# A change to a kernel

A Trainium2 kernel in raw Bass. Each change is traced through the code before it is run; then its result is given, and at the end why.

## The inputs

From the reference program:

~~~python
D_MODEL = 1024
BATCH = 1
SEQ = 1024
DEPTH = 1
ATT_HEADS = 8
ATT_HEAD_DIM = 64
ATT_WIDTH = ATT_HEADS * ATT_HEAD_DIM
Q_BLOCK = 128
FORGET_BIAS_CENTER = 2.0
GM_GROUPS = 4
GM_GROUP_DIM = 128
GM_WIDTH = GM_GROUPS * GM_GROUP_DIM
GM_CHUNK = 128
PEER_HEADS = 8
PEER_KEY_DIM = 256
PEER_HALF = PEER_KEY_DIM // 2
N_KEYS = 128
N_EXPERTS = N_KEYS * N_KEYS
PEER_TOPK = 16
PEER_TOK_BLOCK = 128
IN_COLS = 3 * ATT_WIDTH + ATT_HEADS + 2 * GM_WIDTH + 2 * D_MODEL
SPLIT_POINTS = (ATT_WIDTH, 2 * ATT_WIDTH, 3 * ATT_WIDTH, 3 * ATT_WIDTH + ATT_HEADS,
                3 * ATT_WIDTH + ATT_HEADS + 2 * GM_WIDTH,
                3 * ATT_WIDTH + ATT_HEADS + 2 * GM_WIDTH + D_MODEL)
EPS = 1e-6
kernel_name = "fox_gmlp_peer_adaln_hybrid"
_drawn_inputs = setup_inputs
def setup_inputs(seed: int = 0) -> dict:
    key = jax.random.key(seed)
    ks = jax.random.split(key, 20)
    nrm = jax.random.normal
    L, D = DEPTH, D_MODEL
    return {
        "x": nrm(ks[0], (BATCH, SEQ, D), jnp.float32),
        "c": nrm(ks[1], (BATCH, D), jnp.float32),
        "w_mod": nrm(ks[2], (L, D, 6 * D), jnp.float32) * (0.5 * D ** -0.5),
        "b_mod": nrm(ks[3], (L, 6 * D), jnp.float32) * 0.02,
        "norm1_g": 1.0 + 0.05 * nrm(ks[4], (L, D), jnp.float32),
        "w_in": nrm(ks[5], (L, D, IN_COLS), jnp.float32) * D ** -0.5,
        "b_forget": FORGET_BIAS_CENTER + 0.5 * nrm(ks[6], (L, ATT_HEADS), jnp.float32),
        "ln_v_g": 1.0 + 0.05 * nrm(ks[7], (L, GM_WIDTH), jnp.float32),
        "w_spatial": nrm(ks[8], (L, GM_GROUPS, GM_CHUNK, GM_CHUNK), jnp.float32) * GM_CHUNK ** -0.5,
        "b_spatial": 1.0 + 0.1 * nrm(ks[9], (L, GM_GROUPS, GM_CHUNK), jnp.float32),
        "w_branch_a": nrm(ks[10], (L, ATT_WIDTH, D), jnp.float32) * ATT_WIDTH ** -0.5,
        "w_branch_b": nrm(ks[11], (L, GM_WIDTH, D), jnp.float32) * GM_WIDTH ** -0.5,
        "w_out": nrm(ks[12], (L, D, D), jnp.float32) * D ** -0.5,
        "norm2_g": 1.0 + 0.05 * nrm(ks[13], (L, D), jnp.float32),
        "w_query": nrm(ks[14], (L, D, PEER_HEADS * PEER_KEY_DIM), jnp.float32) * D ** -0.5,
        "sub_keys": nrm(ks[15], (L, PEER_HEADS, 2, N_KEYS, PEER_HALF), jnp.float32) * PEER_HALF ** -0.5,
        "expert_u": nrm(ks[16], (L, N_EXPERTS, D), jnp.float32) * D ** -0.5,
        "expert_v": nrm(ks[17], (L, N_EXPERTS, D), jnp.float32) * PEER_HEADS ** -0.5,
        "final_g": 1.0 + 0.05 * nrm(ks[18], (D,), jnp.float32),
    }
def setup_inputs(seed=0):
    import zlib
    import numpy as np
    out = dict(_drawn_inputs(seed))
    spreads = {}
    factors = {'b_mod': 3.358,
     'norm1_g': 4.522,
     'b_forget': 2.716,
     'ln_v_g': 8.0,
     'b_spatial': 4.318,
     'norm2_g': 14.066}
    for name, (base, spread) in spreads.items():
        noise = np.random.default_rng([zlib.crc32(name.encode()), seed]).standard_normal(out[name].shape)
        drawn = base * np.exp(spread * noise) if base else spread * noise
        out[name] = __import__('jax').numpy.asarray(drawn.astype(out[name].dtype))
    for name, factor in factors.items():
        out[name] = (out[name] * factor).astype(out[name].dtype)
    return out
~~~

## The kernel

This version passes the check below. Parts that the changes do not touch are left out, as marked.

~~~python
from contextlib import ExitStack
import concourse.bass as bass
from concourse import mybir
F32 = mybir.dt.float32
F32R = mybir.dt.float32r
BF16 = mybir.dt.bfloat16
F16 = mybir.dt.float16
U32 = mybir.dt.uint32
ALU = mybir.AluOpType
ACT = mybir.ActivationFunctionType
AX = mybir.AxisListType
P = 128
D = 1024
SEQ = 1024
KD = D // P
TT = SEQ // P
HALF = 512
NH, DH = 8, 64
AW = NH * DH
GG, GD = 4, 128
GW = GG * GD
PH, TOPK, NKEYS = 8, 16, 128
# ... lines 23 to 25 left out
CW = 256
# ... lines 27 to 31 left out
DENSE = SEQ - GATHERED * P
HD = DENSE // 2
# ... lines 34 to 39 left out
class Core:
    def __init__(self, nc, ctx):
        self.nc, self.ctx, self.kept = nc, ctx, KEEP
        self.early, self.early_sems = ExitStack(), []
        self.second, self.second_sems = ExitStack(), []
        self.psum = ctx.enter_context(nc.psum_tensor("psum", [P, 8, HALF], F32))
        self.bank = [self.psum[:, n, :] for n in range(8)]
# ... lines 47 to 74 left out
    def at(self, name, kb, shape, dt=F32):
# ... lines 76 to 79 left out
    if n - start == 1:
        yield start
    else:
        with eng.Fori(start, n) as i:
            yield i
class Halves:
# ... lines 86 to 91 stand in the diff
    def __init__(self, core, tag, raw, hi, lo, cw=CW, free=4, lasting=False):
        self.FREE = free
        self.raw = [core.at(f"{tag}_raw{s}", raw[s], [P, KD, cw]) for s in range(2)]
        self.halves = [Halves(core, f"{tag}_w{s}", hi[s], lo[s], [P, KD, cw]) for s in range(2)]
        self.loaded = core.sems(f"{tag}_loaded", 2, lasting)
        self.hi_done = core.sems(f"{tag}_hi_done", 2, lasting)
        self.lo_done = core.sems(f"{tag}_lo_done", 2, lasting)
        self.products = core.sem(f"{tag}_products", lasting)
        self.evicted = core.sem(f"{tag}_evicted", lasting)
    def load(self, sp, s, i, parts, ahead=False):
# ... lines 102 to 104 left out
        for k, src in parts:
            n = src.shape[0] // P
            sp.dma_start(self.raw[s][:, k:k + n, :], src.rearrange("(k p) n -> p k n", p=P)).then_inc(self.loaded[s], 16)
    def split_hi(self, nc, act, s, i, unit, parts=1):
        act.wait_ge(self.loaded[s], (i + 1) * 16 * parts)
        act.wait_ge(self.products, unit + 1)
        nc.scalar.activation(self.halves[s].hi[:], self.raw[s][:], ACT.Copy).then_inc(self.hi_done[s], 1)
    def split_lo(self, unit_of, eng, s, i, unit):
        eng.wait_ge(self.hi_done[s], i + 2)
        eng.wait_ge(self.products, unit + 1)
        unit_of.tensor_tensor(self.halves[s].lo[:], self.raw[s][:], self.halves[s].hi[:].bitcast(F32),
# ... lines 116 to 121 left out
    def channels_unit(self, nc, pe, bank, s, nb, x, half, unit, kbs=range(KD), xk=0):
        self.unit(nc, pe, bank[:], unit, [
            (w[:, k, nb * P:(nb + 1) * P], v[:, k + xk, half * HALF:(half + 1) * HALF])
            for w, v in passes(self.halves[s], x) for k in kbs])
    def tokens_unit(self, nc, pe, bank, s, x, t, unit):
        self.unit(nc, pe, bank[:, 0:CW], unit, [
            (v[:, k, t * P:(t + 1) * P], w[:, k, :]) for w, v in passes(self.halves[s], x) for k in range(KD)])
    def unit(self, nc, pe, out, unit, operands):
        pe.wait_ge(self.evicted, unit + 1)
        for n, (lhsT, rhs) in enumerate(operands):
            last = nc.tensor.matmul(out, lhsT, rhs, start=n == 0, stop=n == len(operands) - 1)
        last.then_inc(self.products, 1)
def split(nc, hi, lo, src):
    nc.vector.tensor_copy(hi, src)
    nc.vector.drain()
    return nc.vector.tensor_tensor(lo, src, hi.bitcast(F32), ALU.subtract)
def finish_mod(nc, dve, t, columns, a, b, g, first, end, scale, shift):
    cols = slice(first * KD, end * KD)
# ... lines 140 to 145 left out
class Norm:
    def __init__(self, core, tag, xs, kb_xn, kb_squares, kb_tmp, kb_sums):
        self.xs, self.xn = xs, core.at(f"{tag}_xn", kb_xn, [P, TT, D])
        self.squares = core.at(f"{tag}_squares", kb_squares, [P, D])
        self.tmp = [core.at(f"{tag}_tmp{k}", kb_tmp + 2 * k, [P, HALF]) for k in range(4)]
        self.ss, self.root, self.rstd = (core.at(f"{tag}_s{k}", kb_sums + k / 8, [P, TT]) for k in range(3))
        self.ss_done, self.ms_done, self.root_done, self.xn_done, self.turned, self.affine, self.halved, self.saved = (
            core.sem(f"{tag}_{n}") for n in ("ss_done", "ms_done", "root_done", "xn_done", "turned", "affine", "halved", "saved"))
# ... lines 154 to 171 left out
class Begin:
    def __init__(self, nc, core, t, ring, sk, w_query, sub_keys, h):
        self.nc, self.core, self.t, self.ring, self.sk, self.w_query, self.sub_keys, self.h = nc, core, t, ring, sk, w_query, sub_keys, h
        self.sk_t = core.at("rt_sk_t", 144, [P, 2 * PH, NKEYS])
        self.sk_in, self.sk_turned, self.sc_copied = (core.sem(f"rt_{n}", RETRIEVE) for n in ("sk_in", "sk_turned", "sc_copied"))
    def sync(self, sp):
        self.ring.load(sp, 0, 0, [(0, self.w_query[0, :, 0:CW])], ahead=True)
# ... lines 179 to 194 left out
    def split_hi(self, act):
        for s in range(2):
            act.sem_inc(self.ring.hi_done[s], 1)
        act.sem_inc(self.ring.evicted, 2)
# ... lines 199 to 206 left out
class Middle:
    U = 8
    NC = D // CW
    def __init__(self, nc, core, t, x, w_a, w_b, w_out, y, yb_hi, yb_lo, m, h2, x2_dram, begin):
        self.nc, self.core, self.t, self.begin = nc, core, t, begin
        self.x, self.w_a, self.w_b, self.w_out, self.x2_dram = x, w_a, w_b, w_out, x2_dram
# ... lines 213 to 220 stand in the diff
        self.xs = [core.at(f"ro_xs{k}", 64 + 4 * k, [P, D]) for k in range(3)]
        self.xn = [core.at(f"ro_xn{k}", 76 + 4 * k, [P, D]) for k in range(2)]
        self.g1, self.scaled, self.squares = (core.at(f"ro_{n}", 84 + 4 * k, [P, D]) for k, n in enumerate(("g1", "scaled", "squares")))
        self.tmp = [core.at(f"ro_tmp{k}", 184 + 4 * k, [P, KD, P]) for k in range(2)]
        self.ss, self.root, self.rstd = (core.at(f"ro_s{k}", 192 + k / 8, [P, TT]) for k in range(3))
        self.loaded, self.hi_done, self.lo_done = core.sems("mg_loaded", 2), core.sem("mg_hi_done"), core.sem("mg_lo_done")
        self.products, self.evicted = core.sem("mg_products"), core.sem("mg_evicted")
        self.gate_in, self.gate_used = core.sems("mg_gate_in", 2), core.sem("mg_gate_used")
        self.out_loaded, self.out_hi = core.sems("ro_loaded", 2), core.sem("ro_hi")
        self.first_out_lo, self.next_out_lo = core.sem("ro_first_lo"), core.sem("ro_next_lo")
        self.out_products, self.tile_read, self.g_in = core.sem("ro_products"), core.sem("ro_tile_read"), core.sem("ro_g_in")
        self.x_in, self.x2_stored = core.sems("ro_x_in", 3), core.sems("ro_x2_stored", 3)
# ... lines 233 to 240 stand in the diff
            sp.wait_ge(self.hi_done, c - 1)
            sp.wait_ge(self.lo_done, c - 1)
        for n, w in enumerate((self.w_a, self.w_b)):
            sp.dma_start(self.raw[c % 2][:, 4 * n:4 * n + 4, :], w[0, :, cols].rearrange("(k p) n -> p k n", p=P)).then_inc(
                self.loaded[c % 2], 16)
    def load_gates(self, sp, c, b):
        n = 2 * c + b
        if n >= 2:
            sp.wait_ge(self.gate_used, 2 * (n - 1))
        sp.dma_start(self.gate[b][:], self.gates[c * CW + b * P:c * CW + (b + 1) * P]).then_inc(self.gate_in[b], 16)
    def load_out(self, sp, c):
        if c < 2:
            sp.wait_ge(self.hi_done, c + 3)
            sp.wait_ge(self.lo_done, c + 3)
# ... lines 255 to 261 stand in the diff
        if tile >= 3:
            sp.wait_ge(self.x2_stored[k], tile // 3 * 16)
            sp.wait_ge(self.xn_done, tile - 2)
        sp.dma_start(self.xs[k][:], self.x[tile * P:(tile + 1) * P, :]).then_inc(self.x_in[k], 16)
    def sync(self, sp):
        for c in range(1, self.NC):
# ... lines 268 to 270 left out
                self.load_gates(sp, c, b)
        self.load_out(sp, 0)
        self.load_out(sp, 1)
        sp.wait_ge(self.products, self.U * self.NC)
        sp.dma_start(self.g1[:], self.t.gate_rows[0:1, :].to_broadcast([P, D])).then_inc(self.g_in, 16)
        for tile in range(3):
# ... lines 277 to 283 stand in the diff
            sp.wait_ge(self.x2_done, tile + 1)
            sp.dma_start(self.x2_dram[tile * P:(tile + 1) * P, :], self.xs[k][:]).then_inc(self.x2_stored[k], 16)
            if 1 <= tile <= TT - 3:
                self.load_x(sp, tile + 2)
    def sync_end(self, sp):
        for k in range(3):
            sp.wait_ge(self.x2_stored[k], len(range(k, TT, 3)) * 16)
    def split_hi(self, act, c):
        act.wait_ge(self.loaded[c % 2], (c // 2 + 1) * 32)
        if c >= 2:
            act.wait_ge(self.products, self.U * (c - 1))
        self.nc.scalar.activation(self.halves[c % 2].hi[:], self.raw[c % 2][:], ACT.Copy).then_inc(self.hi_done, 1)
    def split_lo(self, eng, unit_of, c):
        eng.wait_ge(self.hi_done, c + 1)
        if c >= 2:
            eng.wait_ge(self.products, self.U * (c - 1))
        unit_of.tensor_tensor(self.halves[c % 2].lo[:], self.raw[c % 2][:], self.halves[c % 2].hi[:].bitcast(F32),
                              ALU.subtract).then_inc(self.lo_done, 1)
    def split_out_hi(self, act, c):
        act.wait_ge(self.out_loaded[c % 2], (c // 2 + 1) * 16)
        act.wait_ge(self.products, self.U * (3 if c == 0 else 4))
        self.nc.scalar.activation(self.out_halves[c].hi[:], self.raw[c % 2][:], ACT.Copy).then_inc(self.out_hi, 1)
    def split_out_lo(self, eng, unit_of, c):
        eng.wait_ge(self.out_hi, c + 1)
        unit_of.tensor_tensor(self.out_halves[c].lo[:], self.raw[c % 2][:], self.out_halves[c].hi[:].bitcast(F32),
# ... lines 309 to 311 left out
    def scalar(self, act):
        nc, t = self.nc, self.t
        for c in range(2, self.NC):
            self.split_hi(act, c)
        for c in range(self.NC):
# ... lines 317 to 344 left out
    def vector(self, dve):
        nc = self.nc
        for n in range(self.U * self.NC):
            c, j = n // self.U, n % self.U
            b, half, side = j // 4, j // 2 % 2, j % 2
            to, k = slice(half * HALF, (half + 1) * HALF), 2 * (j // 2 % 2)
            dve.wait_ge(self.products, n + 1)
            dve.wait_ge(self.gate_in[b], (c + 1) * 16)
            nc.vector.tensor_tensor(self.part[k + side][:], self.core.bank[j % 4], self.gate[b][:, side, to],
# ... lines 354 to 363 stand in the diff
            ps = self.core.psum[:, 2 * (tile % 2):2 * (tile % 2) + 2, :].rearrange("p b n -> p (b n)")
            dve.wait_ge(self.out_products, self.tile_end[tile])
            nc.vector.tensor_tensor(self.scaled[:], ps, self.g1[:], ALU.mult).then_inc(self.tile_read, 1)
            dve.drain()
            dve.wait_ge(self.x_in[tile % 3], (tile // 3 + 1) * 16)
            nc.vector.tensor_tensor(self.xs[tile % 3][:], self.xs[tile % 3][:], self.scaled[:], ALU.add).then_inc(self.x2_done, 1)
        def normed(tile):
            at = slice(tile, tile + 1)
# ... lines 372 to 379 left out
        def halve(tile):
            cols = slice(tile * P, (tile + 1) * P)
            dve.wait_ge(self.affine, tile + 1)
            split(nc, self.h2.hi[:, :, cols], self.h2.lo[:, :, cols], self.tmp[tile % 2][:]).then_inc(self.halved, 1)
# ... lines 384 to 396 left out
    def tensor(self, pe):
        nc = self.nc
        for n in range(self.U * self.NC):
            c, j = n // self.U, n % self.U
            b, half, side = j // 4, j // 2 % 2, j % 2
            tokens, w = slice(half * HALF, (half + 1) * HALF), self.halves[c % 2]
# ... lines 403 to 405 left out
            if n >= 4:
                pe.wait_ge(self.evicted, n - 3)
            out = self.core.bank[j % 4]
            if side:
                out = out.rearrange("p (c t) -> p c t", c=4)
                hi = [self.yb_hi[:, k, tokens].rearrange("p (c t) -> p c t", c=4) for k in range(4)]
                lo = [self.yb_lo[:, half * 4:half * 4 + 4, k * GD:(k + 1) * GD] for k in range(4)]
            else:
                hi, lo = [self.y.hi[:, k, tokens] for k in range(4)], [self.y.lo[:, k, tokens] for k in range(4)]
            ops = [(a[:, 4 * side + k, b * P:(b + 1) * P], v[k]) for a, v in ((w.lo, hi), (w.hi, lo), (w.hi, hi)) for k in range(4)]
            for i, (lhsT, rhs) in enumerate(ops):
                last = nc.tensor.matmul(out, lhsT, rhs, start=i == 0, stop=i == len(ops) - 1)
            last.then_inc(self.products, 1)
        def turn(tile):
            pe.wait_ge(self.xn_done, tile + 1)
            if tile >= 2:
                pe.wait_ge(self.affine, tile - 1)
            for k in range(KD):
# ... lines 424 to 445 stand in the diff
        pe.wait_ge(self.halved, TT // 2)
        self.begin.query(pe, 0)
        pe.wait_ge(self.tile_read, TT)
        for n in range(2):
            self.begin.turn(pe, n)
# ... lines 451 to 454 left out
    def gpsimd(self, pool):
        for c in range(2, self.NC):
            self.split_lo(pool, self.nc.gpsimd, c)
        self.split_out_lo(pool, self.nc.gpsimd, 0)
def front(nc, core, t, x, c_in, b_mod, norm1_g, norm2_g, ln_v_g, b_forget, norm, ring, ring_g, w_in, w_mod, w_spatial, b_spatial,
          h, u_t, gv, v, yb_hi, yb_lo, y, middle, retrieve_ahead):
    staged = [core.at(f"pj_staged{k}", 160 + 2 * k, [P, HALF]) for k in range(4)]
    wm = [core.at(f"gm_wm{s}", 168 + 8 * s, [P, KD, CW]) for s in range(2)]
    column_sum = [core.at(f"gm_column_sum{s}", 184 + s, [P, CW]) for s in range(2)]
# ... lines 464 to 473 left out
    pr_sum = core.at("pr_sum", 101, [P, HALF + CW])
    pr_row = core.at("pr_row", 104, [1, 2 * HALF + CW])
# ... lines 476 to 478 left out
    PIECES = [(0, HALF), (HALF, D), (D, D + HALF), (D + HALF, 2 * D - CW), (2 * D - CW, 2 * D)]
# ... lines 480 to 488 left out
    turned, var_done, root_done, wt_done, vn_done, mixed, read = (
        core.sem(f"gm_{n}") for n in ("turned", "var_done", "root_done", "wt_done", "vn_done", "mixed", "read"))
# ... lines 491 to 495 left out
    slots = [(kind, col + CW * c, c, per) for kind, col, n, per in groups for c in range(n)]
    first = [sum(slot[3] for slot in slots[:n]) for n in range(len(slots) + 1)]
    at_slot = {kind: [n for n, slot in enumerate(slots) if slot[0] == kind][-1] for kind, _, _, _ in groups}
    GV, F, V, LAST = at_slot["gv"], at_slot["f"], at_slot["v"], len(slots) - 1
    TILES = 4 * D // CW
# ... lines 501 to 505 left out
    q, k_hi, k_lo = ([core.at(f"at_{n}{s}", 168 + 12 * s + 4 * c, [P, SEQ], F32R) for s in range(2)]
                     for c, n in enumerate(("q", "k_hi", "k_lo")))
# ... lines 508 to 517 left out
    def place(u):
# ... lines 519 to 529 left out
    with nc.Block() as block:
        @block.sync
        def _(sp):
            def load_mod(m):
                if m >= 2:
                    sp.wait_ge(multiplied, m - 1)
                sp.dma_start(wm[m % 2][:], w_mod[0, :, 2 * D + m * CW:2 * D + (m + 1) * CW].rearrange(
# ... lines 537 to 544 left out
            for m, (lo, hi) in enumerate(PIECES):
                if m == 3:
                    ring.load(sp, 0, 0, [(0, w_in[0, :, slots[0][1]:slots[0][1] + CW])], ahead=True)
                sp.dma_start(pr_wm[:, :, lo:hi], w_mod[0, :, lo:hi].rearrange("(k p) n -> p k n", p=P)).then_inc(pr_wm_in[m], 16)
            ring.load(sp, 1, 0, [(0, w_in[0, :, slots[1][1]:slots[1][1] + CW])], ahead=True)
# ... lines 550 to 554 left out
            for n in range(2, len(slots)):
                ring.load(sp, n % 2, n // 2, [(0, w_in[0, :, slots[n][1]:slots[n][1] + CW])])
# ... lines 557 to 561 left out
            def load_gate(n):
# ... lines 563 to 566 left out
                sp.dma_start(ring_g.raw[n % 2][:], w_in[0, :, col:col + P].rearrange("(k p) n -> p k n", p=P)).then_inc(
                    ring_g.loaded[n % 2], 16)
            def load_head(hd):
                s = hd % 2
                wait(sp, scored, (hd - 1) * TT)
                for part in range(2):
                    rows_at = slice(part * DH, (part + 1) * DH)
                    sp.dma_start(q[s][rows_at, :].bitcast(F32), t.qk_dram[part, hd * DH:(hd + 1) * DH, :]).then_inc(q_in[s], 16)
                    for half, k_half in enumerate((k_hi, k_lo)):
# ... lines 576 to 614 left out
        def _(dve):
# ... lines 616 to 625 left out
            def mod_piece(m, col):
                lo, hi = PIECES[m]
                to = pr_sum[:, col:col + hi - lo]
                dve.wait_ge(pr_wm_in[m], 16)
                nc.vector.tensor_scalar(to, pr_wm[:, 0, lo:hi], t.silu_c[:, 0:1], None, ALU.mult)
                for k in range(1, KD):
                    dve.drain()
                    last = nc.vector.scalar_tensor_tensor(out=to, in0=pr_wm[:, k, lo:hi], scalar=t.silu_c[:, k:k + 1], in1=to,
# ... lines 634 to 641 left out
            for n, (k, half) in enumerate(norm_units):
                dve.wait_ge(norm.affine, n + 1)
                split(nc, h.hi[:, k, half * HALF:(half + 1) * HALF], h.lo[:, k, half * HALF:(half + 1) * HALF],
                      norm.tmp[n % 4][:]).then_inc(norm.halved, 1)
            ring.split_lo(nc.vector, dve, 1, 0, free_at(1))
            def mod_tile(m):
# ... lines 648 to 650 left out
                to = column_sum[m % 2][:]
                nc.vector.tensor_scalar(to, wm[m % 2][:, 0, :], t.silu_c[:, 0:1], None, ALU.mult)
                for k in range(1, KD):
                    dve.drain()
                    last = nc.vector.scalar_tensor_tensor(out=to, in0=wm[m % 2][:, k, :], scalar=t.silu_c[:, k:k + 1], in1=to,
                                                          op0=ALU.mult, op1=ALU.add)
                last.then_inc(multiplied, 1)
            def variances():
                dve.wait_ge(ring.evicted, first[GV + 1] + ring.FREE)
# ... lines 660 to 669 left out
            def normed_gv():
# ... lines 671 to 676 left out
                dve.wait_ge(ring.evicted, first[F + 1] + ring.FREE)
# ... lines 678 to 688 left out
            def gating(n):
# ... lines 690 to 693 left out
                to = slice(half * HALF, (half + 1) * HALF)
# ... lines 695 to 699 left out
                nc.vector.tensor_tensor(flat, flat, u_t[:, g, to], ALU.mult)
                dve.drain()
                nc.vector.tensor_copy(yb_hi[:, g, to], flat)
                dve.drain()
                nc.vector.tensor_tensor(yb_lo[:, half * 4:half * 4 + 4, g * GD:(g + 1) * GD], x,
                                        yb_hi[:, g, to].bitcast(F32).rearrange("p (c t) -> p c t", c=4), ALU.subtract)
            def lower_qk(n, j):
# ... lines 707 to 709 left out
                nc.vector.tensor_tensor(staged_r[2 + use % 2][:], core.bank[(first[n] + j) % 4], staged_r[use % 2][:].bitcast(F32),
                                        ALU.subtract).then_inc(ring.evicted, 1)
# ... lines 712 to 741 left out
            def shift(u):
                hd, s, qt = place(u)
# ... lines 744 to 757 left out
            def copy_late(u):
                hd, s, qt = place(u)
# ... lines 760 to 765 left out
            def divide(u):
                hd, s, qt = place(u)
# ... lines 768 to 782 left out
            for n in range(8):
                to = slice((n % 2) * HALF, (n % 2 + 1) * HALF)
                dve.wait_ge(y_hi, 2 * n + 1)
                nc.vector.tensor_tensor(y.lo[:, n // 2, to], core.bank[n % 4], y.hi[:, n // 2, to].bitcast(F32),
# ... lines 787 to 790 left out
        def _(pe):
# ... lines 792 to 797 left out
            for m in BY_ROW:
                lo, hi = PIECES[m]
                pe.wait_ge(pr_wm_in[m], 16)
                for k in range(KD):
                    last = nc.tensor.matmul(core.bank[2 + m // 2][0:1, 0:hi - lo], t.silu_c[:, k:k + 1], pr_wm[:, k, lo:hi],
                                            start=k == 0, stop=k == KD - 1)
                last.then_inc(row_product, 1)
            for n, (m, col) in enumerate(BY_ROW.items()):
                pe.wait_ge(row_done, n + 1)
                lo, hi = PIECES[m]
                for b in range((hi - lo) // P):
                    at = lo // P + b
                    nc.tensor.transpose(core.bank[1][:, at:at + 1], pr_row[0:1, col + b * P:col + (b + 1) * P], t.ident[0:1, 0:1])
            for n, (m, col) in enumerate(BY_COLUMN.items()):
# ... lines 812 to 828 left out
            def column_sums(m):
                pe.wait_ge(multiplied, m + 1)
                for b in range(CW // P):
                    at = m * CW // P + b
# ... lines 833 to 843 left out
            for n, (kind, col, c, per) in enumerate(slots):
                ring.ready(pe, n % 2, n // 2)
                for j in range(per):
# ... lines 847 to 851 left out
                    elif kind == "f":
# ... lines 853 to 871 left out
            def gate_half(step):
                n, unit, part = step // 4, step // 2, step % 2
                if part == 0:
# ... lines 875 to 878 left out
                    pe.wait_ge(ring_g.evicted, unit + 1)
                half = unit % 2
                ops = [(w[:, kb, :], hh[:, kb, half * HALF:(half + 1) * HALF])
                       for w, hh in passes(ring_g.halves[n % 2], h) for kb in range(KD)]
                for m in range(part * 12, part * 12 + 12):
                    last = nc.tensor.matmul(core.bank[7], ops[m][0], ops[m][1], start=m == 0, stop=m == len(ops) - 1)
                if part:
                    last.then_inc(ring_g.products, 1)
            def score(u):
                hd, s, qt = place(u)
# ... lines 889 to 891 left out
                if u == 0:
                    pe.wait_ge(ring.evicted, first[LAST + 1] + ring.FREE)
# ... lines 894 to 903 left out
            def turn_prob(u):
                hd, s, qt = place(u)
# ... lines 906 to 914 left out
            def weigh(u):
                hd, s, qt = place(u)
# ... lines 917 to 925 left out
            for g, part in enumerate((2, 5)):
                last = nc.tensor.transpose(core.bank[4][0:KD, g * P:(g + 1) * P],
                                           t.mod[:, part * KD:(part + 1) * KD], t.ident[:])
# ... lines 929 to 949 left out
        def _(act):
            for s in range(2):
                act.sem_inc(ring.hi_done[s], 1)
            act.sem_inc(ring.evicted, 4)
            for s in range(2):
                act.sem_inc(ring_g.hi_done[s], 1)
            act.sem_inc(ring_g.evicted, 1)
# ... lines 957 to 962 left out
            for n, (m, col) in enumerate(BY_ROW.items()):
# ... lines 964 to 967 left out
                lo, hi = PIECES[m]
                nc.scalar.activation(pr_row[0:1, col:col + hi - lo], core.bank[2 + m // 2][0:1, 0:hi - lo], ACT.Copy)
                act.drain().then_inc(row_done, 1)
            act.wait_ge(a_ready, 1)
            for n, (k, half) in enumerate(norm_units):
# ... lines 973 to 978 left out
            for n, (kind, col, c, per) in enumerate(slots):
# ... lines 980 to 984 left out
                for j in range(per):
# ... lines 986 to 988 left out
                    if kind == "gv":
                        ins = nc.scalar.activation(gv[:, j, c * CW:(c + 1) * CW], bank[:, 0:CW], ACT.Gelu_apprx_tanh)
                    elif kind == "v":
                        ins = nc.scalar.activation(v[:, j, c * CW:(c + 1) * CW], bank[:, 0:CW], ACT.Copy)
                    elif kind == "u":
                        ins = nc.scalar.activation(u_t[:, 2 * c + j % 2, (j // 2) * HALF:(j // 2 + 1) * HALF],
                                                   bank[:], ACT.Gelu_apprx_tanh)
                    elif kind == "f":
                        ins = nc.scalar.activation(z[0:NH, j * HALF:(j + 1) * HALF], bank[0:NH, :], ACT.Identity,
                                                   bias=t.b_forget[0:NH, 0:1])
                    else:
                        use = 4 * c + j
                        wait(act, stored[use % 2], 16 * (use // 2))
                        if use >= 2:
                            act.wait_ge(ring.evicted, at - 1 + ring.FREE)
                        nc.scalar.activation(staged_r[use % 2][:], bank[:], ACT.Copy).then_inc(qk_hi, 1)
                    if kind != "qk":
                        ins.then_inc(ring.evicted, 1)
# ... lines 1007 to 1016 left out
            def evict_gate(r):
                act.wait_ge(ring_g.products, ring_g.produced(r))
                act.wait_ge(stored[r % 4], 16 * (QK_USES + r // 4))
                if r < 2:
                    act.wait_ge(ring.evicted, first[LAST + 1] + ring.FREE)
                nc.scalar.activation(staged[r % 4][:], core.bank[7], ACT.Sigmoid).then_inc(ring_g.evicted, 1)
            def exp(u):
                hd, s, qt = place(u)
# ... lines 1025 to 1029 left out
            def copy(u):
                hd, s, qt = place(u)
# ... lines 1032 to 1050 left out
            for n in range(8):
                to = slice((n % 2) * HALF, (n % 2 + 1) * HALF)
# ... lines 1053 to 1055 left out
                nc.scalar.activation(y.hi[:, n // 2, to], core.bank[n % 4], ACT.Copy).then_inc(y_hi, 1)
# ... lines 1057 to 1060 left out
        def _(pool):
# ... lines 1062 to 1073 left out
            for use in range(2 * QK_USES):
                c, j = use // 4, use % 4
                rows_at = slice(c * CW + (j % 2) * P, c * CW + (j % 2 + 1) * P)
                pool.wait_ge(qk_hi, use + 1)
                pool.dma_start(t.qk_dram[0, rows_at, (j // 2) * HALF:(j // 2 + 1) * HALF], staged_r[use % 2][:].bitcast(F32)).then_inc(stored[use % 2], 16)
                pool.wait_ge(ring.evicted, first[QK + c] + j + 1 + ring.FREE)
                pool.dma_start(t.qk_dram[1, rows_at, (j // 2) * HALF:(j // 2 + 1) * HALF],
                               staged_r[2 + use % 2][:].bitcast(F32)).then_inc(stored[2 + use % 2], 16)
            for r in range(2 * GATE_SLOTS):
                pool.wait_ge(ring_g.evicted, r + 1 + ring_g.FREE)
# ... lines 1084 to 1086 left out
class Ahead:
# ... lines 1088 to 1092 left out
    def __init__(self, nc, core, t, expert_u, expert_u_t, h):
        self.nc, self.core, self.t, self.h = nc, core, t, h
        self.u_columns = expert_u_t
        self.u_rows = expert_u[0].rearrange("(i j) d -> j i d", j=NKEYS)
        self.dram = core.dram("ahead_dram", [self.BLOCKS, P, 2, HD])
        self.un_in, self.stored = core.sems("ah_un_in", 2, True), core.sems("ah_stored", 2, True)
        self.turned, self.hi_out, self.left, self.lo_out, self.hidden, self.gelued = (
            core.sem(f"ah_{n}", True) for n in ("turned", "hi_out", "left", "lo_out", "hidden", "gelued"))
        self.raised, self.lowered = core.sem("ah_raised", RETRIEVE), core.sem("ah_lowered", RETRIEVE)
    def place_heads(self):
        at = self.core.at
# ... lines 1104 to 1109 left out
        at = self.core.at
# ... lines 1111 to 1149 left out
    def hide(self, pe, n, m, half):
# ... lines 1151 to 1155 left out
        to = slice(half * HD, (half + 1) * HD)
        ops = [(a[:, k, :], b[:, k, to]) for a, b in ((self.ut_lo[m], self.h.hi), (self.ut_hi[m], self.h.lo), (self.ut_hi[m], self.h.hi))
# ... lines 1158 to 1183 left out
def retrieve(nc, core, t, ring, begin, w_query, h, pick_i, pick_j, gate, ahead, h_rows):
# ... lines 1185 to 1195 left out
    best, place = core.at("rt_best", 199, [P, TT, TOPK]), core.at("rt_place", 199.5, [P, TT, TOPK], U32)
# ... lines 1197 to 1210 left out
    U = 4
    JOBS, FIRST_JOB = ahead.IN_HEADS, ahead.FIRST
    with nc.Block() as block:
# ... lines 1214 to 1280 left out
        def _(pe):
# ... lines 1282 to 1284 left out
            def scores(h, half):
                pe.wait_ge(q_copied, h * U + 2 * half + 2)
                for m in range(2 * half, 2 * half + 2):
                    pe.wait_ge(sc_copied, 4 + h * U + m - 1)
# ... lines 1289 to 1326 left out
        def _(act):
# ... lines 1328 to 1342 left out
            def queries(d, j):
                act.wait_ge(ring.products, ring.produced(d * U + j))
                nc.scalar.activation(q[:, j % 2, j // 2 * HALF:(j // 2 + 1) * HALF], core.bank[j % 2], ACT.Copy)
                act.drain().then_inc(q_copied, 1)
                act.sem_inc(ring.evicted, 1)
            def score(d, half):
                if d >= 2 and half == 0:
                    act.wait_ge(searched, d - 1)
                for m in range(2 * half, 2 * half + 2):
                    act.wait_ge(scored, d * U + m + 1)
# ... lines 1353 to 1395 left out
        def _(dve):
# ... lines 1397 to 1411 left out
            def search(h, s, parts=1):
                for part in range(parts):
                    dve.wait_ge(sc_copied, h * 4 + (4 + 4 // parts * (part + 1)))
# ... lines 1415 to 1508 left out
class Scatter:
    G = 16
    def __init__(self, nc, core, t, ahead):
        self.nc, self.core, self.t, self.ahead = nc, core, t, ahead
        G, B = self.G, t.WB
        self.NG, self.GROUPS, self.TILES = B // G, DENSE // G, DENSE // B
        self.JOBS = ahead.BLOCKS - ahead.HEADS
        assert 3 * self.JOBS <= self.GROUPS
        self.it, self.jt = core.at("sc_it", 172, [P, SEQ], F16), core.at("sc_jt", 174, [P, SEQ], F16)
        self.gp = [core.at(f"sc_g{k}", 176 + 2 * k, [P, SEQ], F16) for k in range(2)]
        self.iota = core.at("sc_iota", 196, [P, NKEYS, 2], F16)
        places = [*range(140, 172, 4)]
        self.hot_j = [core.at(f"sc_hj{s}", places.pop(), [P, G // 2, NKEYS, 2], F16) for s in range(2)]
        self.hot_i, hot_g0, hot_g1 = ([core.at(f"sc_{n}{s}", places.pop(), [P, G // 2, NKEYS, 2], F16) for s in range(2)]
                                      for n in ("hi", "hg", "hl"))
        self.hot_g = [hot_g0, hot_g1]
        self.w = [core.at(f"sc_w{s}", 64 - 64 * s, [P, NKEYS, B]) for s in range(2)]
        self.copied, self.hot_dve, self.placed, self.evicted = (core.sem(f"sc_{n}") for n in ("copied", "hot_dve", "placed", "evicted"))
        self.stored, self.first_stored = core.sems("sc_stored", 2), core.sem("sc_first_stored")
        self.FIRST_STEPS = 4
    GATE_SCALE = 2.0 ** 15
    def prepare(self, pick_i, pick_j, gate, g_row, g_gate):
        nc, core, t = self.nc, self.core, self.t
# ... lines 1532 to 1583 left out
    def tensor(self, pe, then):
# ... lines 1585 to 1588 left out
        for g in range(self.GROUPS):
            pe.wait_ge(self.hot_dve, g + 1)
            for q in range(self.G // 4):
                if g >= 1:
                    pe.wait_ge(self.evicted, 4 * (g - 1) + q + 1)
# ... lines 1594 to 1611 left out
    def scalar(self, act, then):
# ... lines 1613 to 1615 left out
        for g in range(self.GROUPS):
# ... lines 1617 to 1620 left out
            for q in range(self.G // 4):
                act.wait_ge(self.copied, 4 * g + q + 1)
                b0 = (g % self.NG) * self.G + q * 4
                self.nc.scalar.activation(self.w[s][:, :, b0:b0 + 4], self.core.bank[4 + q].rearrange("p (t j) -> p j t", t=4), ACT.Copy,
                                          scale=1.0 / self.GATE_SCALE).then_inc(self.evicted, 1)
# ... lines 1626 to 1630 left out
            if g == self.GROUPS - 1:
                act.wait_ge(self.evicted, 4 * self.GROUPS)
# ... lines 1633 to 1643 left out
    def sync(self, sp, then):
# ... lines 1645 to 1647 left out
        for g in range(self.GROUPS):
# ... lines 1649 to 1653 left out
            if g % self.NG == self.NG - 1 and tile < self.TILES - 1:
                sp.wait_ge(self.evicted, 4 * (g + 1))
# ... lines 1656 to 1660 left out
def experts(nc, core, t, expert_u, expert_u_t, expert_v, h, h_rows, acc, g_row, g_gate, ahead, scatter, end):
# ... lines 1662 to 1665 left out
    KEPT = NKEPT // 2
# ... lines 1667 to 1733 left out
    def load_u(sp, i, j, first=False):
# ... lines 1735 to 1747 left out
    def load_pre(sp, i, second=False):
# ... lines 1749 to 1758 left out
    with nc.Block() as block:
# ... lines 1760 to 1793 left out
        def _(pool):
            u_all, v_all = expert_u[0], expert_v[0]
            def gather(all_rows, to, s, col, done):
                nc.gpsimd.indirect_dma_start(to[:], None, all_rows, bass.IndirectOffsetOnAxis(row[s][:, col:col + 1], 0)).then_inc(done, 16)
# ... lines 1798 to 1825 left out
        def _(pe):
# ... lines 1827 to 1829 left out
            def hide(n, bank):
                e, half = n // 2, n % 2
                ops = [(ut(a, e, k), b[:, k, half * HD:(half + 1) * HD])
# ... lines 1833 to 1836 left out
            def share(s, tt, out, kept, v):
                ops = [(a[s if e < 2 else 1][e % 2][:, tt * P:(tt + 1) * P], b(e))
# ... lines 1839 to 1901 left out
        def _(act):
# ... lines 1903 to 1943 left out
            def gelu_dots(c, part):
                act.wait_ge(dotted, c * 2 + (part + 1))
                to = slice(3 * part, 3 * part + 3)
                nc.scalar.activation(act_dot[:, to], dot[:, to], ACT.Gelu_apprx_tanh).then_inc(dot_gelued, 1)
# ... lines 1948 to 2009 left out
        def _(dve):
# ... lines 2011 to 2016 left out
            def split_u(i, j, e):
                dve.wait_ge(u_hi, blocks_before(i, j, e + 1 + PRIME))
                nc.vector.tensor_tensor(ut_block(h.lo, e), un[:, e], ut_block(h.hi, e).bitcast(F32), ALU.subtract).then_inc(u_lo, 1)
            def split_v(c):
                dve.wait_ge(v_hi, c + (1 + PRIME))
                nc.vector.tensor_tensor(vh.lo[:], vn[:], vh.hi[:].bitcast(F32), ALU.subtract).then_inc(v_lo, 1)
# ... lines 2023 to 2028 left out
            def row_add(c, k):
# ... lines 2030 to 2033 left out
                to = acc[:, DENSE // P + k % 3, :]
# ... lines 2035 to 2037 left out
            def lower(i, j, n, first=False):
                e, to = n // 2, slice(n % 2 * HD, (n % 2 + 1) * HD)
# ... lines 2040 to 2059 left out
            def shares(i, j, banks, splitting=0, part=None):
                c = i * PERIOD + j
                def add(n):
                    to = acc[:, KEPT + n, j % 2 * HALF:(j % 2 + 1) * HALF]
                    dve.wait_ge(summed, c * NU + (n + 1 + PRIME))
                    nc.vector.tensor_tensor(to, core.bank[banks[n]], to, ALU.add).then_inc(added, 1)
# ... lines 2066 to 2085 left out
            dve.wait_ge(scatter.evicted, 4 * scatter.GROUPS)
# ... lines 2087 to 2136 left out
            nc.vector.tensor_tensor(h.lo[:, 0:2, :], v_flat(vn), h.hi[:, 0:2, :].bitcast(F32), ALU.subtract).then_inc(v_lo, 1)
            shares(NI, 2, share_banks(2))
            def add_last(n):
                to = acc[:, KEPT + n, HALF:D]
                dve.wait_ge(summed, (NSTEP - 1) * NU + (n + 1 + PRIME))
                nc.vector.tensor_tensor(to, core.bank[share_banks(PERIOD - 1)[n]], to, ALU.add).then_inc(added, 1)
            end.vector(dve, add_last)
class Finish:
# ... lines 2145 to 2147 left out
    def __init__(self, nc, core, t, final_g, acc, out):
        self.nc, self.core, self.t, self.final_g, self.acc, self.out = nc, core, t, final_g, acc, out
        self.xs = [core.at(f"fi_xs{n}", kb, [P, size, D]) for n, (kb, size) in enumerate(((40, 6), (104, 2)))]
        self.g2, self.fg = core.at("fi_g2", 112, [P, D]), core.at("fi_fg", 116, [P, D])
        self.squares = core.at("fi_squares", 120, [P, D])
        self.ss, self.root, self.inv = (core.at(f"fi_s{k}", 124 + k / 8, [P, TT]) for k in range(3))
        self.x_in, self.g_in = core.sems("fi_x_in", len(self.LOADS) - 1), core.sems("fi_g_in", 2)
        self.summed, self.squared, self.averaged, self.rooted, self.normed, self.stored = (
            core.sem(f"fi_{n}") for n in ("summed", "squared", "averaged", "rooted", "normed", "stored"))
# ... lines 2157 to 2170 left out
    def vector(self, dve, add_last):
        nc, acc = self.nc, self.acc
        def total(k):
# ... lines 2174 to 2179 left out
            dve.wait_ge(self.x_in[max(n for n, at in enumerate(self.LOADS) if at <= k)], 16)
# ... lines 2181 to 2214 left out
        core = Core(nc, ctx)
# ... lines 2216 to 2268 left out
def kernel(**inputs):
# ... lines 2270 to 2280 left out
    args["expert_u_t"] = nc.dram_tensor("in_expert_u_t", (NKEYS // 2, P, 2, D), F32, kind="ExternalInput").ap()
# ... lines 2282 to 2285 left out
~~~

## The check

Each version is built for the chip and then run in the instruction-level simulator with its race detector on. The run must end, and the outputs must be finite and agree with the reference within bounds. A version can fail by a data race, a semaphore race, a deadlock, NaN or inf, wrong values, a read of memory that it has not written, or a refusal by the build. The simulator fills memory that was never written with NaN and refuses most reads of bytes that still belong to an earlier tile. The race detector takes semaphore waits and drains, with what follows from them, as order. Queue order serves between TensorE's matmuls and transposes, except in the row-tile case below; on another engine it does not order a compute instruction's write after an earlier compute instruction's read, whatever the distance. It also counts as data races, when nothing orders them, two engines on one PSUM bank and 32-partition quadrant, reads included; two matmuls from different row tiles of one tiling mode into one bank and quadrant; and two Pool instructions in which different Q7 cores both read or both write the same 16 partitions, the cores being counted from each operand's start partition. A wait on an engine's compute instruction covers its earlier compute instructions. Most reads of SBUF or PSUM bytes last written under another tensor's name are refused, padding included.

## Change 1, to the kernel above

~~~diff
--- before.py
+++ after.py
@@ -86,6 +86,9 @@
     def __init__(self, core, name, kb_hi, kb_lo, shape):
         self.hi = core.at(name + "_hi", kb_hi, shape, F32R)
         self.lo = core.at(name + "_lo", kb_lo, shape, F32R)
+class Part:
+    def __init__(self, halves, at):
+        self.hi, self.lo = halves.hi[:, at], halves.lo[:, at]
 def passes(w, x):
     return ((w.lo, x.hi), (w.hi, x.lo), (w.hi, x.hi))
 class WeightRing:
@@ -213,8 +216,8 @@
         self.y, self.yb_hi, self.yb_lo, self.m, self.h2 = y, yb_hi, yb_lo, m, h2
         self.raw = [core.at(f"mg_raw{s}", 168 + 8 * s, [P, KD, CW]) for s in range(2)]
         self.halves = [Halves(core, f"mg_w{s}", 136 - 8 * s, 152 - 8 * s, [P, KD, CW]) for s in range(2)]
-        places = ((136, 152), (128, 144), (0, 8), (16, 24))
-        self.out_halves = [Halves(core, f"ro_w{c}", *places[c], [P, KD, CW]) for c in range(self.NC)]
+        self.out_pairs = [Halves(core, f"ro_pair{k}", *place, [P, 2, KD, CW]) for k, place in enumerate(((128, 144), (0, 16)))]
+        self.out_halves = [Part(self.out_pairs[c // 2], self.out_columns(c) % 2) for c in range(self.NC)]
         self.gate = [core.at(f"mg_gate{b}", 184 + 8 * b, [P, 2, SEQ]) for b in range(2)]
         self.part = [core.at(f"mg_part{k}", 160 + 2 * k, [P, HALF]) for k in range(4)]
         self.gates = t.gate_dram.rearrange("(a n) t -> n a t", a=2)
@@ -233,8 +236,10 @@
         self.x2_done, self.squared, self.averaged, self.rooted, self.xn_done, self.turned, self.affine, self.halved = (
             core.sem(f"ro_{n}") for n in ("x2_done", "squared", "averaged", "rooted", "xn_done", "turned", "affine", "halved"))
         self.order = [(c, tile) for c in range(self.NC) for tile in range(2)] + [
-            (c, tile) for tile in range(2, TT) for c in range(self.NC)]
+            (k, tile) for tile in range(2, TT) for k in range(2)]
         self.tile_end = [max(n for n, (_, tl) in enumerate(self.order) if tl == tile) + 1 for tile in range(TT)]
+    def out_columns(self, c):
+        return (1, 0, 2, 3)[c]
     def load_merge(self, sp, c):
         cols = slice(c * CW, (c + 1) * CW)
         if c >= 2:
@@ -255,7 +260,8 @@
         else:
             sp.wait_ge(self.out_hi, c - 1)
             self.out_lo_ready(sp, c - 2)
-        sp.dma_start(self.raw[c % 2][:], self.w_out[0, :, c * CW:(c + 1) * CW].rearrange("(k p) n -> p k n", p=P)).then_inc(
+        at = self.out_columns(c) * CW
+        sp.dma_start(self.raw[c % 2][:], self.w_out[0, :, at:at + CW].rearrange("(k p) n -> p k n", p=P)).then_inc(
             self.out_loaded[c % 2], 16)
     def load_x(self, sp, tile):
         k = tile % 3
@@ -277,7 +283,7 @@
             self.load_x(sp, tile)
         self.load_out(sp, 2)
         self.load_out(sp, 3)
-        sp.wait_ge(self.gate_used, 2 * 2 * self.NC + 1)
+        sp.wait_ge(self.gate_used, 2 * 2 * self.NC)
         self.begin.sync(sp)
         for tile in range(TT):
             k = tile % 3
@@ -354,10 +360,9 @@
                                     ALU.mult).then_inc(self.evicted, 1)
             if side:
                 dve.drain()
-                nc.vector.tensor_tensor(self.part[k][:], self.part[k][:], self.part[k + 1][:], ALU.add).then_inc(self.gate_used, 1)
-                dve.drain()
-                split(nc, self.m.hi[:, 2 * c + b, to], self.m.lo[:, 2 * c + b, to], self.part[k][:])
-        dve.drain().then_inc(self.gate_used, 1)
+                nc.vector.tensor_tensor(self.part[k][:], self.part[k][:], self.part[k + 1][:], ALU.add)
+                dve.drain()
+                split(nc, self.m.hi[:, 2 * c + b, to], self.m.lo[:, 2 * c + b, to], self.part[k][:]).then_inc(self.gate_used, 1)
         for c in range(1, self.NC):
             self.split_out_lo(dve, nc.vector, c)
         def add_up(tile):
@@ -424,22 +429,28 @@
                 last = nc.tensor.transpose(self.core.bank[4 + 2 * (tile % 2) + k // 4][:, (k % 4) * P:(k % 4 + 1) * P],
                                            self.xn[tile % 2][:, k * P:(k + 1) * P], self.t.ident[:])
             last.then_inc(self.turned, 1)
-        pe.wait_ge(self.evicted, self.U * self.NC)
-        pe.wait_ge(self.gate_used, 2 * 2 * self.NC + 1)
+        pe.wait_ge(self.gate_used, 2 * 2 * self.NC - 1)
         self.begin.prime_tensor(pe)
         for n, (c, tile) in enumerate(self.order):
+            tokens = slice(tile * P, (tile + 1) * P)
             if n < 2 * self.NC:
                 pe.wait_ge(self.out_hi, c + 1)
                 self.out_lo_ready(pe, c)
-            elif c == 0:
-                pe.wait_ge(self.tile_read, tile - 1)
-            w = self.out_halves[c]
-            out = self.core.bank[2 * (tile % 2) + c // 2][:, (c % 2) * CW:(c % 2 + 1) * CW]
-            ops = [(v[:, k, tile * P:(tile + 1) * P], a[:, k, :]) for a, v in passes(w, self.m) for k in range(KD)]
+                b, side = 2 * tile + c // 2, self.out_columns(c) % 2
+                pe.wait_ge(self.evicted, self.U * self.NC - 3 + b)
+                out = self.core.bank[b][:, side * CW:(side + 1) * CW]
+                ops = [(v[:, k, tokens], a[:, k, :]) for a, v in passes(self.out_halves[c], self.m) for k in range(KD)]
+            else:
+                if c == 0:
+                    pe.wait_ge(self.tile_read, tile - 1)
+                if tile == TT // 2:
+                    pe.wait_ge(self.gate_used, 2 * 2 * self.NC)
+                out = self.core.bank[2 * (tile % 2) + c].rearrange("p (a n) -> p a n", a=2)
+                ops = [(v[:, k, tokens], a[:, :, k, :]) for a, v in passes(self.out_pairs[c], self.m) for k in range(KD)]
             for i, (lhsT, rhs) in enumerate(ops):
                 last = nc.tensor.matmul(out, lhsT, rhs, start=i == 0, stop=i == len(ops) - 1)
             last.then_inc(self.out_products, 1)
-            if c == self.NC - 1 and tile >= 2:
+            if c == 1 and tile >= 2:
                 for k in ((0, 1) if tile == 2 else (tile - 1,)):
                     turn(k)
         pe.wait_ge(self.tile_read, TT - 1)
~~~

### Trace

1. The hunks, in order.
- `Part`: a view `[:, at]` of a `Halves`.
- `out_pairs`: `ro_pair0` (hi 128, lo 144 KiB) and `ro_pair1` (hi 0, lo 16), shape `[P, 2, KD, CW]`, replace four `ro_w{c}` tensors.
- `order`: tiles 2 to 7 get two units each; `tile_end` follows.
- `out_columns` = (1, 0, 2, 3); `load_out` takes its columns from it.
- SP wait before `begin.sync`: `gate_used` 17 becomes 16.
- DVE: the `gate_used` increment moves from the add to the end of `split`; the final drain and its increment go.
- PE: the waits `evicted` ≥ 32 and `gate_used` ≥ 17 become `gate_used` ≥ 15, per-bank `evicted` waits and `gate_used` ≥ 16 at tile 4; matmuls become paired, 512 wide; the `turn` condition changes.

2. Placement. A `[P, KD, CW]` fp32 half is 8·256·4 = 8 KiB, a pair 16 KiB. The slot is `out_columns(c) % 2` = 1, 0, 0, 1.
- c=0: pair0 slot 1, hi 136, lo 152 (old 136, 152).
- c=1: pair0 slot 0, hi 128, lo 144 (old 128, 144).
- c=2: pair1 slot 0, hi 0, lo 16 (old 0, 8).
- c=3: pair1 slot 1, hi 8, lo 24 (old 16, 24).
Could c=2's lo at 16–24 or c=3's hi at 8–16 hit a live tensor? ACT writes c=2, 3 after `act.wait_ge(self.products, self.U * 4)`. DVE writes lo after `out_hi` ≥ c+1, which follows that wait. All four places in 0–32 KiB are therefore written after merge unit 31, as the swapped ones were. Each slot is written through its `ro_pair` view by `split_out_hi` and `split_out_lo` before PE reads it under that name.

3. Columns. c=0 loads w_out columns 256–512 into slot 1; b = 2·tile, side 1, bank columns 256–512. c=1 loads 0–256, side 0. c=2 loads 512–768, b = 2·tile+1, side 0. c=3 loads 768–1024, side 1. `ps` reads banks 2·(tile%2) and the next as 1024 columns in order, which matches. For tile ≥ 2, `a[:, :, k, :]` is `[P, 2, 256]`; pair0 gives columns 0–256 then 256–512, pair1 gives 512–1024. `out` is the bank as `[P, 2, 256]`, 512 fp32, one bank. The merge loop already uses a three-dimensional `out` and `rhs` in F32R, and the later step of 2048 elements stays inside the row and under 32768. The values agree.

4. Counts. `order` has 8 + 12 = 20 entries. Tile 0 sits at n = 0, 2, 4, 6, so `tile_end` = 7, 8, 10, 12, …, 20; PE posts 20 increments. The first eight units wait for `out_hi` and `out_lo_ready` for c = 0…3, so both pairs are complete before n = 8. `c == 1 and tile >= 2` fires once per tile: turns 0 and 1 at tile 2, then 2…6, as before. In tiles 0 and 1 the two groups of a bank run one after the other, each 24 matmuls long with its own `start`; clearing bits leaves the finished half's data.

5. `gate_used`. Odd j gives 4 increments per c, 16 in all. `load_gates` n waits for 2(n−1): n=2 needs 2, n=7 needs 12. Increments 1 and 2 follow units 1 and 3, the last readers of `gate[0]` for c=0; a wait on the later subtract covers the earlier multiply. DVE needs `gate_in[0]` ≥ 32 only at unit 8, by when 4 are posted, so no cycle forms. The largest wait is 16, which is reached.

6. Reads of `m` on PE. Increment 15 is unit 29 (c=3, b=1, half 0); increment 16 is unit 31 (half 1). Tiles 0–3 read tokens 0–512, all k: covered by 15. Tile 4 waits for 16 before both units, and tiles 5–7 follow on PE. `m.lo` carries the increment and `m.hi` precedes it with a drain.

7. Banks 0–3 against DVE's merge reads. Units 28…31 read banks 0…3 and post `evicted` 29…32. The wait is 29 + b: n=0 bank 0 needs 29, n=1 bank 2 needs 31, n=4 bank 1 needs 30, n=5 bank 3 needs 32. Each matches its bank. While DVE reads bank 2 or 3, PE writes only bank 0. `add_up(0)` reads banks 0–1 after `out_products` ≥ 7, while n=7 writes bank 3. Tile 2 waits for `tile_read` ≥ 1 before banks 0–1; both units are behind it.

8. `prime_tensor` now runs after `gate_used` ≥ 15, no longer after 17. Its body is left out. In `Begin`, ACT's priming consists of `sem_inc` calls.

9. Removed DVE drains, on `part`. Unit n odd ends with `split`, whose subtract reads `part[k]`. k alternates: j=0,1 → 0; j=2,3 → 2; j=4,5 → 0. The next write of `part[0]` is two units later. Between them lies unit j=3's `dve.drain()` after its multiply, which orders it. The add is still followed by a drain before `split`.

10. The removed final drain. After the loop DVE runs `split_out_lo` c = 1…3, writing 144–152, 16–24 and 24–32. Does the last subtract (reads `part[2]` at 164 KiB and `m.hi`, writes `m.lo`) touch these? `part` lies at 160–168, outside. `m` is read later by PE, so it cannot share bytes with the out halves. Then `add_up` writes `scaled` (88 KiB) after `out_products` ≥ 7. `halve` writes `h2`, whose place is left out; it follows `add_up`'s `dve.drain()`, which covers the subtract.

11. Other users of `gate_used`. SP waits for 16 before `begin.sync`. Increment 16 sits on the last merge instruction on DVE and covers all earlier ones, the same reach as the old drain's 17. SP loads c = 2 and 3 before this wait; they need `out_hi`, GpSimd's `split_out_lo(0)` and DVE's `split_out_lo(1)`, which do not depend on `begin.sync`. Could `tmp` at 184–192, over `gate[0]`, be written early? `affine` follows `turned`, which follows tile 2 on PE, after `evicted` ≥ 32, so the gate reads are finished. `ss` at 192 over `gate[1]` follows `x2_done`, after `add_up`'s drain.

12. Early PE reads of slot c=0. `split_out_hi(0)` overwrites `mg_w0` after `products` ≥ 24, the last use of `halves[0]` (c=2). Its addresses and waits are unchanged. `xs`, `g1` are loaded after SP's `products` ≥ 32.

13. Weighing. No fault appears in the printed lines: placements, column order, counts and bank waits agree. The riskiest new accesses are PE's start on bank 0 and on `m` while DVE still finishes units 30 and 31. They are closed by `pe.wait_ge(self.evicted, self.U * self.NC - 3 + b)`, by `gate_used` ≥ 15, and by `gate_used` ≥ 16 at `tile == TT // 2`. The remaining doubt is the unseen `prime_tensor` and the unseen scheduling lines. The forecast is a pass.

Verdict before the run: it passes the check (chance of passing: 80 in 100).

### Result

The version passed the check. It also gave the right result on a Trainium2 chip.

## Why change 1 passed

A near version read memory that it had not written, or went out of bounds:

~~~text
RuntimeError: Attempt to read data for sbuf tensor ro_pair0_lo_122 (id: 79) accessed memory that's potentially conflicting with
  - ro_w0_lo_114 (line 76, 
~~~

From that version to this one:

~~~diff
--- before.py
+++ after.py
@@ -87,4 +87,7 @@
         self.hi = core.at(name + "_hi", kb_hi, shape, F32R)
         self.lo = core.at(name + "_lo", kb_lo, shape, F32R)
+class Part:
+    def __init__(self, halves, at):
+        self.hi, self.lo = halves.hi[:, at], halves.lo[:, at]
 def passes(w, x):
     return ((w.lo, x.hi), (w.hi, x.lo), (w.hi, x.hi))
@@ -214,7 +217,6 @@
         self.raw = [core.at(f"mg_raw{s}", 168 + 8 * s, [P, KD, CW]) for s in range(2)]
         self.halves = [Halves(core, f"mg_w{s}", 136 - 8 * s, 152 - 8 * s, [P, KD, CW]) for s in range(2)]
-        places = ((136, 152), (128, 144), (0, 16), (8, 24))
-        self.out_halves = [Halves(core, f"ro_w{c}", *places[c], [P, KD, CW]) for c in range(self.NC)]
         self.out_pairs = [Halves(core, f"ro_pair{k}", *place, [P, 2, KD, CW]) for k, place in enumerate(((128, 144), (0, 16)))]
+        self.out_halves = [Part(self.out_pairs[c // 2], self.out_columns(c) % 2) for c in range(self.NC)]
         self.gate = [core.at(f"mg_gate{b}", 184 + 8 * b, [P, 2, SEQ]) for b in range(2)]
         self.part = [core.at(f"mg_part{k}", 160 + 2 * k, [P, HALF]) for k in range(4)]
~~~

The change adds a paired read, `passes(self.out_pairs[c], self.m)`, for tiles 2 to 7. It reads bytes that `split_out_hi` and `split_out_lo` write through `self.out_halves[c]`. The rule comes from the check and its message: most reads of bytes last written under another tensor's name are refused. The line that keeps this right is `self.out_halves = [Part(self.out_pairs[c // 2], self.out_columns(c) % 2) for c in range(self.NC)]`. Each `Part` is a slice of `ro_pair0` or `ro_pair1`, so writer and reader share one name.

The near version kept separate `ro_w{c}` tensors at `((136, 152), (128, 144), (0, 16), (8, 24))`, the same bytes as the pairs. `ro_w0_lo` lay at 152–160 KiB, inside `ro_pair0_lo` at 144–160 KiB. `passes` begins with `(w.lo, x.hi)`, so the first matmul of tile 2 is likely the read of `ro_pair0_lo_122` that the message sets against `ro_w0_lo_114`. The addresses agree in both versions, so that refusal concerns names; the near version on a chip is not run.

The other risk, PE starting while DVE finishes the merge, is closed by `pe.wait_ge(self.evicted, self.U * self.NC - 3 + b)`, which gives 29 + b, and by `gate_used` at 15 and, at tile 4, 16.

The trace in hindsight. Step 2 decided it: each slot is written through its `ro_pair` view before PE reads it under that name, the property whose absence the near version's message reports. Steps 6 and 7 closed the early start on `m` and banks 0–3. Steps 7 and 9 hold false sentences, neither of which touches the result. Step 7 says that PE writes only bank 0 while DVE reads bank 2 or 3; unit n=1 needs only `evicted` ≥ 31, so it may write bank 2 while unit 31 still reads bank 3, which is harmless because the banks differ. Step 9 speaks of removed drains, but the change removes only the final one and keeps both drains inside the loop. It also puts the next write of `part[0]` two units after the `split` at j=1; that write is at j=4, three units later, and the drain at j=3 orders it as the step says. Step 8 rested on the left-out body of `prime_tensor`; step 10 on the left-out places of `m` and `h2`; steps 4 and 11 on the left-out `out_lo_ready`; step 11 also on the left-out ACT lines that write `tmp` and post `affine`. The pass settles these doubts for the race detector, and the chip run gave the right result.

To carry over. When several SBUF tensors are merged into one wider operand at the same addresses, check that every writer writes through a slice of the new tensor, since the simulator refuses most reads of bytes last written under another name. When one end-of-phase wait is split into earlier ones, match each new count to the last reader of that bank and the last writer of those columns.
